# A change to a kernel

A Trainium2 kernel in raw Bass. Each change is traced through the code before it is run; then its result is given, and at the end why.

## The inputs

From the reference program:

~~~python
D_MODEL = 1024
BATCH = 1
SEQ = 256
DEPTH = 2
CTX_LEN = 256
GRID_W = 64
EPS = 1e-6
ROPE_BASE = 10000.0
Q_BLOCK = 128
MLA_HEADS = 4
MLA_Q_RANK = 256
MLA_KV_RANK = 128
MLA_NOPE_DIM = 128
MLA_ROPE_DIM = 64
MLA_V_DIM = 128
GLA_HEADS = 4
GLA_DK = 64
GLA_DV = 128
GLA_GATE_RANK = 16
GLA_TAU = 16.0
GLA_CHUNK = 64
DIFF_HEADS = 8
DIFF_DIM = 64
FFN_DIM = 2816
N_EXPERTS = 8
TOP_K = 2
EXPERT_DIM = 3584
MOE_BLOCK = 128
N_EVEN = (DEPTH + 1) // 2
N_ODD = DEPTH // 2
IN_A_SIZES = (MLA_Q_RANK, MLA_KV_RANK, MLA_ROPE_DIM,
              GLA_HEADS * GLA_DK, GLA_HEADS * GLA_DK, GLA_HEADS * GLA_DV, GLA_HEADS * GLA_DV,
              GLA_GATE_RANK, GLA_GATE_RANK)
IN_A_DIM = sum(IN_A_SIZES)
MIX_A_DIM = MLA_HEADS * MLA_V_DIM + GLA_HEADS * GLA_DV
MIX_C_DIM = DIFF_HEADS * 2 * DIFF_DIM
kernel_name = 'hybrid_mla_gla_diffattn_moe_dit'
~~~

The reference program's inputs, by name, type and shape:

~~~text
x: float32 [1, 256, 1024]
c: float32 [1, 1024]
ctx: float32 [1, 256, 1024]
c_ctx: float32 [1024]
w_mod: float32 [2, 1024, 6144]
b_mod: float32 [2, 6144]
g_pre_mix: float32 [2, 1024]
g_post_mix: float32 [2, 1024]
g_pre_ffn: float32 [2, 1024]
g_post_ffn: float32 [2, 1024]
w_in_a: float32 [1, 1024, 2016]
mla_g_q: float32 [1, 256]
mla_w_uq: float32 [1, 256, 768]
mla_g_kv: float32 [1, 128]
mla_w_ukv: float32 [1, 128, 1024]
gla_w_gate_f: float32 [1, 16, 256]
gla_b_gate_f: float32 [1, 256]
gla_w_gate_b: float32 [1, 16, 256]
gla_b_gate_b: float32 [1, 256]
gla_g_out: float32 [1, 128]
w_out_a: float32 [1, 1024, 1024]
w_qkv_c: float32 [1, 1024, 3072]
diff_lq1: float32 [1, 64]
diff_lk1: float32 [1, 64]
diff_lq2: float32 [1, 64]
diff_lk2: float32 [1, 64]
diff_g_out: float32 [1, 128]
w_out_c: float32 [1, 1024, 1024]
ffn_w_gate: float32 [1, 1024, 2816]
ffn_w_up: float32 [1, 1024, 2816]
ffn_w_down: float32 [1, 2816, 1024]
moe_w_router: float32 [1, 1024, 8]
moe_w_gate: float32 [1, 8, 1024, 3584]
moe_w_up: float32 [1, 8, 1024, 3584]
moe_w_down: float32 [1, 8, 3584, 1024]
~~~

## The kernel

This version passes the check below. Parts that the changes do not touch are left out, as marked.

~~~python
import math
from contextlib import ExitStack
import numpy as np
import concourse.bass as bass
from concourse import mybir
D, T_CTX, T_LAT = 1024, 256, 256
T = T_CTX + T_LAT
KT = D // 128
TT = T // 128
EPS = 1e-6
MLA_H, Q_RANK, KV_RANK, NOPE, ROPE, VD = 4, 256, 128, 128, 64, 128
MLA_SCALE = (NOPE + ROPE) ** -0.5
# ... lines 13 to 16 left out
DIFF_SCALE = DIFF_D ** -0.5
# ... lines 18 to 38 left out
PARAM, PARAM_W = columns(
# ... lines 40 to 45 stand in the diff
        split.append(len(pieces))
        linear(label, src, index, KT, c0, c1, last)
    def linear(label, src, index, rows, c0, c1, last):
        kmax = PIECE // (c1 - c0)
        n = -(-rows // kmax)
        step = -(-rows // n)
        where[label] = []
        for k0 in range(0, rows, step):
# ... lines 54 to 68 stand in the diff
    split_linear("gq", "w_in_a", 0, COLS_A["gq"], COLS_A["gk"], ("gq", 1))
# ... lines 70 to 82 left out
    tiles.extend(("qr", p) for p in range(2))
    tiles.extend(("kn", h) for h in range(4))
# ... lines 85 to 104 stand in the diff
        split_linear(("fu", n), "ffn_w_up", 0, 256 * n, 256 * n + 256, ("u", 2 * n + 1))
        tiles.extend([("g", 2 * n), ("g", 2 * n + 1), ("u", 2 * n), ("u", 2 * n + 1)])
# ... lines 107 to 114 stand in the diff
        tiles.extend([("qk", 2 * n), ("qk", 2 * n + 1)])
    for n in range(4):
        split_linear(("v1", n), "w_qkv_c", 0, 2048 + 256 * n, 2304 + 256 * n, ("v1", 3, n // 2))
# ... lines 118 to 127 stand in the diff
    tiles.extend([("pos", 0), ("pos", 1), "cnt"])
    return pieces, where, {name: i for i, name in enumerate(tiles)}, split
def pipelined(scores, probs, outs, units):
    steps = []
    for u in range(2):
        steps += scores(u)
    for u in range(units):
        if u + 2 < units:
            steps += scores(u + 2)
        if u % 2 == 0 and u:
            steps.append(outs(u // 2 - 1))
# ... lines 139 to 144 stand in the diff
    return pipelined(lambda u: [("s1", u), ("s2", u)], lambda u: ("dT", u), lambda g: ("do", g), DIFF_H * 2)
def expert_order():
    steps, at = [], 0
    for c in range(EC):
        for kind in "gu":
# ... lines 150 to 159 left out
def vector_order():
    after = {}
    for c in range(EC):
        before = piece_of("d", c - 1) + 1 if c else piece_of("u", 0) + 1
        after.setdefault(min(piece_of("u", c) + 3, PER_EXPERT - 1), []).append(("hidden", c))
        after.setdefault(min(before + 2, PER_EXPERT - 1), []).append(("transposed", c))
    steps = []
# ... lines 167 to 172 left out
def build(nc, stream, const_dram, param_dram, x_dram, out_dram):
# ... lines 174 to 178 left out
    with ctx:
        def sb(name, width, dt=f32):
            return ctx.enter_context(nc.sbuf_tensor(name, [128, width], dt))
        A_ = sb("AREA", 15360 + SPLITS * PIECE)
        area_end = nc.sbuf_base
        X_ = sb("X", KT * T)
        H_ = sb("H", KT * T)
# ... lines 186 to 190 left out
        MOD_ = sb("MOD", 2 * 48 * 2)
        COEF_ = sb("COEF", 2 * 4 * 16)
        SC_ = sb("SC", 16)
        SMALL = sb("SMALL", 64)
        STAT = sb("STAT", 96)
        MROW = sb("MROW", 512)
# ... lines 197 to 210 left out
        def view(t, start, *shape):
            n = int(np.prod(shape))
            v = t[:, start:start + n]
            if len(shape) == 2:
                v = v.rearrange("p (a b) -> p a b", b=shape[1])
            if len(shape) == 3:
                v = v.rearrange("p (a b c) -> p a b c", b=shape[1], c=shape[2])
            return v
        X, H = view(X_, 0, KT, T), view(H_, 0, KT, T)
        MOD = view(MOD_, 0, 2 * 48, 2)
        SC = view(SC_, 0, KT, 2)
        COEF = view(COEF_, 0, 8, 8, 2)
        def const(name):
            return C[:, CONST[name][0]:CONST[name][1]]
        def param(name, a=0, b=None):
            s, e = PARAM[name]
            return PR[:, s + a:(e if b is None else s + b)]
        IDENT, ONES, ROT = const("ident"), const("ones"), const("rot")
# ... lines 229 to 231 left out
        m0 = 8192
        CQ, CKV, KR = view(A_, m0, 2, T), A_[:, m0 + 1024:m0 + 1536], A_[:, m0 + 1536:m0 + 2048]
        QN, KN = view(A_, m0 + 2048, 4, T), view(A_, m0 + 4096, 4, T)
        QR, V = view(A_, m0 + 6144, 2, T), view(A_, m0 + 7168, TT, 512)
# ... lines 236 to 242 stand in the diff
        EX, AA = view(A_, m0 + 2048, 2, 2 * T), view(A_, m0 + 4096, 2, 2 * T)
        ATT = view(A_, m0 + 6144, 4, T)
# ... lines 245 to 275 left out
        def sem(name):
            if name not in made:
                made[name] = ctx.enter_context(nc.semaphore(name))
            return made[name]
# ... lines 280 to 282 left out
        def bank(name):
            return PS[:, tile_no[name] % BANKS, :]
        def wait_written(eng, name):
            eng.wait_ge(written, tile_no[name] + 1)
        def wait_drained(eng, name):
            eng.wait_ge(drained[tile_no[name] % BANKS], tile_no[name] // BANKS + 1)
        def drained_by(ins, name):
            ins.then_inc(drained[tile_no[name] % BANKS], 1)
# ... lines 291 to 298 left out
        def weight(label, kt):
            for n, k0, k1, cols in where[label]:
                if k0 <= kt < k1:
                    return slot(n)[:, (kt - k0) * cols:(kt - k0 + 1) * cols]
        def wait_weight(eng, label, kt):
            for n, k0, k1, cols in where[label]:
                if k0 == kt:
                    wait_piece(eng, n)
# ... lines 307 to 345 left out
        def _(pe):
            def claim(name):
                n = tile_no[name]
                if n >= BANKS:
                    pe.wait_ge(drained[n % BANKS], n // BANKS)
                return PS[:, n % BANKS, :]
            def done(ins, name):
                written_so_far[0] += 1
                assert tile_no[name] + 1 == written_so_far[0], name
                ins.then_inc(written, 1)
            written_so_far = [0]
            def mm(out, lhsT, rhs, start, stop):
                return nc.tensor.matmul(out, lhsT, rhs, start=start, stop=stop)
            def linear(name, label, cols, rhs, n, first, rows=KT, ready=None):
                b = claim(name)
                for kt in range(rows):
                    if first:
                        wait_weight(pe, label, kt)
                    if ready is not None:
                        ready(kt)
                    w = weight(label, kt)[:, cols[0]:cols[1]]
                    i = mm(b[0:cols[1] - cols[0], 0:n], w, rhs(kt), kt == 0, kt == rows - 1)
                done(i, name)
# ... lines 369 to 391 left out
            def split_token_major(stage, names, labels):
                bs = [claim(name) for name in names]
                for half, label in enumerate(labels):
                    wait_split(label)
                    for t, name in enumerate(names):
                        for kt in range(KT):
                            i = three(bs[t][:, 256 * half:256 * half + 256],
                                      split_x(stage, kt, 128 * t, 128 * t + 128), split_weight(label, kt, 0, 256),
# ... lines 400 to 423 stand in the diff
                    ready(k)
                    i = mm(b[:, 0:n], ONES, sq(k), k == 0, k == tiles - 1)
                done(i, name)
            def norm_sum(i, sq, n):
                sum_squares(("ss", i), sq, n, KT,
# ... lines 429 to 435 stand in the diff
                    pe.wait_ge(sem("h_ready"), KT * stage + kt + 1)
# ... lines 437 to 470 left out
            for t in range(TT):
                b = claim(("gx", t))
                for d in range(2):
# ... lines 474 to 479 stand in the diff
            for t in range(TT):
                wait_drained(pe, ("v", t))
            pe.wait_ge(sem("mla_roped"), 3)
            for kind, u in mla_steps():
# ... lines 484 to 496 left out
                else:
                    wait_drained(pe, ("pT", 2 * u))
                    wait_drained(pe, ("pT", 2 * u + 1))
# ... lines 500 to 524 left out
                wait_drained(pe, ("gk", m))
# ... lines 526 to 531 stand in the diff
                    for k in range(2):
# ... lines 533 to 535 left out
            for d in range(2):
                for lv in range(6):
                    pe.wait_ge(sem("level_ready"), 6 * d + lv + 1)
# ... lines 539 to 544 stand in the diff
            for d in range(2):
                for p in range(2):
                    for r in range(2):
                        b = claim(("U", d, p, r))
                        for t in range(TT):
                            for hh in range(2):
                                i = mm(b[64 * hh:64 * hh + 64, 128 * t:128 * t + 128],
                                       KHT[64 * r:64 * r + 64, TT * d + t, 128 * p + 64 * hh:128 * p + 64 * hh + 64],
# ... lines 553 to 558 stand in the diff
            for h in range(GLA_H):
# ... lines 560 to 579 left out
            for m in range(8):
                def y_ready(kt):
                    if kt < 4:
                        wait_drained(pe, ("o", 2 * kt + 1))
                    else:
# ... lines 585 to 593 stand in the diff
                    split_linear(1, ("f" + x, n), [((x, 2 * n + j), pair[j]) for j in range(2)], first=(x, n) == ("g", 0))
# ... lines 595 to 602 stand in the diff
                             first=n == QK_ORDER[0])
# ... lines 604 to 614 left out
            for kind, u in diff_steps():
# ... lines 616 to 627 left out
                else:
                    wait_drained(pe, ("dT", 2 * u))
                    wait_drained(pe, ("dT", 2 * u + 1))
                    b = claim(("do", u))
# ... lines 632 to 643 stand in the diff
                b = claim(("lg", t))
# ... lines 645 to 745 left out
        def _(act):
# ... lines 747 to 751 left out
            act.dma_start(C[:], const_dram).then_inc(sem("const_loaded"), 16)
# ... lines 753 to 765 stand in the diff
            def root_of(name, n, w):
                wait_written(act, name)
                root(bank(name)[:, 0:w], n)
            def squares(src, dst, lo, hi, ready=None):
                for j in range(4):
                    if ready is not None:
                        ready(j)
# ... lines 773 to 779 stand in the diff
                        act.wait_ge(sem("x_scaled"), 4 * stage + kt // 2 + 1)
                    for s in streams:
                        h = H[:, kt, 256 * s:256 * s + 256]
                        i = nc.scalar.activation(h, h, ACT.Identity, scale=COEF[:, 4 * layer + which, kt, s:s + 1],
                                                 bias=MOD[:, 48 * layer + 8 * seg + kt, s:s + 1])
# ... lines 785 to 789 left out
            def input_high(stage, kt):
                act.wait_ge(sem("h_ready"), KT * stage + kt + 1)
                nc.scalar.activation(HH[stage][:, kt, :], H[:, kt, :], ACT.Copy).then_inc(sem("h_hi"), 1)
            def split(k):
# ... lines 794 to 796 left out
                nc.scalar.activation(high(k)[:, 0:w], slot(split_pieces[k])[:, 0:w],
                                     ACT.Copy).then_inc(sem("high_made"), 1)
            def copy_out(name, dst, src=None, func=ACT.Copy, **kw):
                wait_written(act, name)
# ... lines 801 to 807 stand in the diff
# ... lines 808 to 816 left out
            drained_by(nc.scalar.activation(KR[64:128, :], bank("kr")[0:64, :], ACT.Copy), "kr")
# ... lines 818 to 839 left out
            def attend(steps):
                for kind, u in steps:
                    if kind == "s":
                        keys = (2 if u % TT < 2 else 4) * 128
                        act.wait_ge(sem("mla_max"), u + 1)
                        if u >= 3:
                            wait_written(act, ("pT", u - 3))
                        drained_by(nc.scalar.activation(PB[:, u % 3, 0:keys], bank(("s", u))[:, 0:keys], ACT.Exp,
                                                        bias=STAT[:, u:u + 1], scale=MLA_SCALE,
                                                        accum_out=STAT[:, 32 + u:33 + u]), ("s", u))
                    elif kind == "pT":
                        n = 2 if u % TT < 2 else 4
                        g, q = u // 2, u % 2
                        if g >= 2:
                            wait_written(act, ("o", g - 2))
                        copy_out(("pT", u), PT[:, g % 2, 0:n, 128 * q:128 * q + 128],
                                 bank(("pT", u))[:, 0:128 * n].rearrange("p (k q) -> p k q", q=128))
                    elif kind in ("s1", "s2"):
                        j = kind == "s2"
                        act.wait_ge(sem("diff_max"), 2 * u + j + 1)
                        if u >= 3:
                            wait_written(act, ("dT", u - 3))
                        drained_by(nc.scalar.activation((E2 if j else E1)[:, u % 3, :], bank((kind, u)), ACT.Exp,
                                                        bias=STAT[:, 16 * j + u:16 * j + u + 1], scale=DIFF_SCALE,
                                                        accum_out=STAT[:, 32 + 16 * j + u:33 + 16 * j + u]), (kind, u))
                    elif kind == "dT":
                        g, q = u // 2, u % 2
                        if g >= 2:
                            wait_written(act, ("do", g - 2))
                        copy_out(("dT", u), PT1[:, g % 2, :, 128 * q:128 * q + 128],
                                 bank(("dT", u)).rearrange("p (k q) -> p k q", q=128))
                    elif kind == "do":
# ... lines 872 to 882 stand in the diff
            for d in range(2):
# ... lines 884 to 889 left out
# ... lines 890 to 901 stand in the diff
# ... lines 902 to 906 left out
# ... lines 907 to 918 stand in the diff
# ... lines 919 to 921 left out
            for n in range(FT // 2):
                for m in (2 * n, 2 * n + 1):
                    wait_written(act, ("g", m))
                    drained_by(nc.scalar.activation(FF[:, m, :], bank(("g", m)), ACT.Silu), ("g", m))
# ... lines 926 to 930 left out
# ... lines 931 to 943 stand in the diff
            split(k0 + 2)
            for i, n in enumerate(QK_ORDER):
# ... lines 946 to 950 left out
# ... lines 951 to 956 stand in the diff
                copy_out(("yc", m), YO1[:, m, :], bank(("yc", m))[:, 0:256])
# ... lines 958 to 963 stand in the diff
# ... lines 964 to 969 left out
            def expert(e, blocks):
                def split(q):
# ... lines 972 to 975 left out
                    nc.scalar.activation(HI[:, q % SPLITS * PIECE:(q % SPLITS + 1) * PIECE], slot(n),
                                         ACT.Copy).then_inc(sem("hi_made"), 1)
# ... lines 978 to 980 left out
                nc.scalar.activation(XH[:, 0:1024 * blocks], banks(0, 2 * blocks), ACT.Copy).then_inc(sem("x_hi"), 1)
                for kind, c in vector_order():
# ... lines 983 to 992 left out
                    elif kind == "transposed":
                        act.wait_ge(sem("hidden_T"), EC * e + c + 1)
                        nc.scalar.activation(by_block(HTH, blocks), PS[:, 2:2 + blocks, :],
                                             ACT.Copy).then_inc(sem("ht_hi"), 1)
                act.wait_ge(sem("piece_used"), PER_EXPERT * e + PER_EXPERT)
                nc.scalar.activation(YS[:, 0:1024 * blocks], banks(4, 2 * blocks), ACT.Copy).then_inc(sem("y_copied"), 1)
# ... lines 999 to 1008 left out
        def _(dve):
            count = {}
            V_ = nc.vector
            def do(ins, name="dve_step"):
                count[name] = count.get(name, 0) + 1
                ins.then_inc(sem(name), 1)
                dve.wait_ge(sem(name), count[name])
# ... lines 1016 to 1036 stand in the diff
                drain(V_.reciprocal(out, bank(name)[:, 0:width]), name)
            def scaled(i, src, lo, hi, stage=None):
                w = hi - lo
                rstd(("ss", i), RST[:, 0:w], D, w)
                for j in range(4):
# ... lines 1042 to 1044 left out
                    V_.tensor_tensor(H[:, 2 * j:2 * j + 2, lo:hi], src[:, 2 * j:2 * j + 2, lo:hi],
                                     RST[:, 0:w].unsqueeze(1).to_broadcast([128, 2, w]),
                                     ALU.mult).then_inc(sem("x_scaled"), 1)
# ... lines 1048 to 1059 left out
            def residual(i, y, layer, which, streams, ready="x_ready"):
                w = 256 * len(streams)
                if i is not None:
                    rstd(("ss", i), RST[:, 0:w], D, w)
# ... lines 1064 to 1070 stand in the diff
                        ins = V_.scalar_tensor_tensor(x, y[:, kt, 256 * n:256 * n + 256],
# ... lines 1072 to 1078 left out
            for a, b, name, f in ((0, 2, "g_q", math.sqrt(Q_RANK)), (2, 3, "g_kv", math.sqrt(KV_RANK)),
                                  (3, 4, "g_gla", math.sqrt(DV)), (4, 5, "g_diff", math.sqrt(2 * DIFF_D) * (1.0 - LAM_INIT))):
                do(V_.tensor_scalar(SMALL[:, a:b], param(name), f, None, ALU.mult))
# ... lines 1082 to 1089 stand in the diff
                split(k)
# ... lines 1091 to 1097 left out
            for d, name in enumerate(("af", "ab")):
                wait_written(dve, name)
                drain(V_.tensor_copy(AF[0:16, d, :], bank(name)[0:16, :]), name)
            for p in range(2):
                wait_written(dve, ("qr", p))
                drain(V_.tensor_copy(QR[:, p, :], bank(("qr", p))), ("qr", p))
            for t in range(TT):
                wait_written(dve, ("v", t))
                drain(V_.tensor_copy(V[:, t, :], bank(("v", t))), ("v", t))
# ... lines 1107 to 1114 left out
            def attend(steps):
                for kind, u in steps:
                    if kind == "s":
                        keys = (2 if u % TT < 2 else 4) * 128
                        wait_written(dve, ("s", u))
                        do(V_.reduce_max(STAT[:, u:u + 1], bank(("s", u))[:, 0:keys], axis=AX.X))
                        do(V_.tensor_scalar(STAT[:, u:u + 1], STAT[:, u:u + 1], -MLA_SCALE, None, ALU.mult), "mla_max")
                    elif kind == "pT":
                        keys = (2 if u % TT < 2 else 4) * 128
                        wait_drained(dve, ("s", u))
                        do(V_.reciprocal(STAT[:, 32 + u:33 + u], STAT[:, 32 + u:33 + u]))
                        do(V_.tensor_scalar(PB[:, u % 3, 0:keys], PB[:, u % 3, 0:keys], STAT[:, 32 + u:33 + u], None,
                                            ALU.mult), "probs")
                    elif kind == "o":
                        wait_written(dve, ("o", u))
                        drain(V_.tensor_copy(H[:, u // 2, 256 * (u % 2):256 * (u % 2) + 256], bank(("o", u))[:, 0:256]),
                              ("o", u))
                    elif kind in ("s1", "s2"):
                        j = kind == "s2"
                        c = 16 * j + u
                        wait_written(dve, (kind, u))
                        do(V_.reduce_max(STAT[:, c:c + 1], bank((kind, u)), axis=AX.X))
                        do(V_.tensor_scalar(STAT[:, c:c + 1], STAT[:, c:c + 1], -DIFF_SCALE, None, ALU.mult), "diff_max")
                    elif kind == "dT":
                        wait_drained(dve, ("s1", u))
                        wait_drained(dve, ("s2", u))
                        do(V_.reciprocal(STAT[:, 32 + u:33 + u], STAT[:, 32 + u:33 + u]))
                        do(V_.reciprocal(STAT[:, 48 + u:49 + u], STAT[:, 48 + u:49 + u]))
                        do(V_.tensor_scalar(E2[:, u % 3, :], E2[:, u % 3, :], STAT[:, 48 + u:49 + u], SMALL[:, 10:11],
                                            ALU.mult, ALU.mult))
                        do(V_.scalar_tensor_tensor(E1[:, u % 3, :], E1[:, u % 3, :], STAT[:, 32 + u:33 + u],
                                                   E2[:, u % 3, :], ALU.mult, ALU.subtract), "diff_probs")
# ... lines 1147 to 1158 stand in the diff
                wait_written(dve, ("att", "diag", h))
                a = ATT[:, h, :].rearrange("p (c t) -> p c t", t=128)
                drained_by(V_.tensor_tensor(a, bank(("att", "diag", h)).rearrange("p (c t) -> p c t", t=128),
                                            const("diag2").unsqueeze(1).to_broadcast([128, TT, 128]), ALU.mult),
                           ("att", "diag", h))
            for h in range(GLA_H):
                wait_drained(dve, ("att", "diag", h))
# ... lines 1166 to 1185 left out
            def decayed(n):
                d, m = n // 6, LEVELS[n % 6]
                qh = 1 - d
                blocks = lambda a: a.rearrange("p (b u m) -> p b u m", u=2, m=m)
                dve.wait_ge(sem("level_exp"), n + 1)
                if n < 2:
                    for t in range(TT):
                        wait_written(dve, ("kT", n, t))
                else:
                    wait_written(dve, ("att", ((n - 2) // 6, (n - 2) % 6), 3))
                V_.tensor_tensor(blocks(AA[:, n % 2, :])[:, :, qh, :], blocks(EX[:, n % 2, :])[:, :, qh, :],
                                 blocks(A_[:, 0:1024])[:, :, qh, :], ALU.mult)
                do(V_.tensor_tensor(blocks(AA[:, n % 2, :])[:, :, 1 - qh, :], blocks(EX[:, n % 2, :])[:, :, 1 - qh, :],
                                    blocks(A_[:, 1024:2048])[:, :, 1 - qh, :], ALU.mult), "level_ready")
            def add_scores(n):
                mask = C[:, CONST["masks"][0] + 128 * n:CONST["masks"][0] + 128 * n + 128].bitcast(u32)
                for h in range(GLA_H):
                    name = ("att", (n // 6, n % 6), h)
                    wait_written(dve, name)
                    drained_by(V_.copy_predicated(ATT[:, h, :].rearrange("p (c t) -> p c t", t=128),
                                                  mask.unsqueeze(1).to_broadcast([128, TT, 128]),
                                                  bank(name).rearrange("p (c t) -> p c t", t=128)), name)
# ... lines 1208 to 1219 stand in the diff
                for p in range(2):
# ... lines 1221 to 1224 left out
                    for j, c in enumerate(left):
# ... lines 1226 to 1230 left out
                        else:
                            k = 64 + 16 * d + 8 * p + c
                            ins = V_.scalar_tensor_tensor(state(d, p, nxt), state(d, p, c), STAT[:, k:k + 1], u,
                                                          ALU.mult, ALU.add)
                        if lasts[c % 2] == c:
# ... lines 1236 to 1241 stand in the diff
            for h in range(GLA_H):
# ... lines 1243 to 1246 left out
                do(V_.tensor_tensor(y, y, GR[:, h, :], ALU.mult), "gla_out")
# ... lines 1248 to 1257 stand in the diff
            split(k0 + 1)
            split(k0 + 2)
            for n in range(FT // 2):
                if 2 * n + 3 < FT:
                    split(k0 + 2 * n + 3)
                for m in (2 * n, 2 * n + 1):
                    wait_written(dve, ("u", m))
                    wait_drained(dve, ("g", m))
# ... lines 1266 to 1276 stand in the diff
                split(k0 + k)
# ... lines 1278 to 1280 left out
            for n in range(2):
                for t in range(TT):
                    wait_written(dve, ("v1", t, n))
                    drained_by(V_.tensor_copy(V1[:, t, 512 * n:512 * n + 512], bank(("v1", t, n))), ("v1", t, n))
                if n == 0:
                    split(k0 + 11)
            for m in range(8):
                wait_written(dve, ("rot", m))
                s2 = const("sin").unsqueeze(1).to_broadcast([128, 2, 256])
                drain(V_.tensor_tensor(TMP[:].rearrange("p (a b) -> p a b", b=256),
                                       bank(("rot", m)).rearrange("p (a b) -> p a b", b=256), s2, ALU.mult), ("rot", m))
# ... lines 1292 to 1303 stand in the diff
            GATE, SPOS, CMP = view(RT, 80, 2, E), view(RT, 96, 2, E + 1), view(RT, 128, 8, 8)
            CMQ = view(RT, 192, 8, 8)
            for t in range(2):
                wait_written(dve, ("lg", t))
                drain(V_.tensor_copy(LG[:, t, :], bank(("lg", t))[:, 0:E]), ("lg", t))
# ... lines 1309 to 1429 left out
def kernel(**inputs):
# ... lines 1431 to 1439 left out
        for kind, c, _ in expert_order():
# ... lines 1441 to 1450 left out
    param = np.zeros((128, PARAM_W), np.float32)
    def put(name, v, rows=128):
# ... lines 1453 to 1468 left out
    args = [nc.dram_tensor(n, v.shape, _mybir.dt.float32, kind="ExternalInput").ap() for n, v in arrays.items()]
    args.append(nc.dram_tensor("out_dram", (D, T_LAT), _mybir.dt.float32, kind="ExternalOutput").ap())
# ... lines 1471 to 1473 left out
~~~

## The check

Each version is built for the chip and then run in the instruction-level simulator with its race detector on. The run must end, and the outputs must be finite and agree with the reference within bounds. A version can fail by a data race, a semaphore race, a deadlock, NaN or inf, wrong values, a read of memory that it has not written, or a refusal by the build. The simulator fills memory that was never written with NaN and refuses most reads of bytes that still belong to an earlier tile. The race detector takes semaphore waits and drains, with what follows from them, as order. Queue order serves between TensorE's matmuls and transposes, except in the row-tile case below; on another engine it does not order a compute instruction's write after an earlier compute instruction's read, whatever the distance. It also counts as data races, when nothing orders them, two engines on one PSUM bank and 32-partition quadrant, reads included; two matmuls from different row tiles of one tiling mode into one bank and quadrant; and two Pool instructions in which different Q7 cores both read or both write the same 16 partitions, the cores being counted from each operand's start partition. A wait on an engine's compute instruction covers its earlier compute instructions. Most reads of SBUF or PSUM bytes last written under another tensor's name are refused, padding included.

## Change 1, to the kernel above

~~~diff
--- before.py
+++ after.py
@@ -40,6 +40,9 @@
     ("c", 16), ("g_pre_mix", 16), ("g_post_mix", 16), ("g_pre_ffn", 16), ("g_post_ffn", 16),
     ("b_mod", 96), ("g_q", 2), ("g_kv", 1), ("g_gla", 1), ("g_diff", 1),
     ("lq1", 64), ("lk1", 64), ("lq2", 64), ("lk2", 64), ("router", 64), ("w_gate", 512), ("b_gate", 512))
+MOD_LEVELS = {1: 8, 3: 9, 5: 10, 7: 11, 9: 12}
+def mod_rows(g):
+    return [x for x in (g - 1, g) if (x == g - 1 and g not in (0, 4)) or (x == g and g in (3, 23))]
 def plan():
     pieces, where, tiles, split = [], {}, [], []
     def split_linear(label, src, index, c0, c1, last):
@@ -54,15 +57,12 @@
             k1 = min(k0 + step, rows)
             where[label].append((len(pieces), k0, k1, c1 - c0))
             pieces.append((src, index, k0, k1, c0, c1, last))
-    def mod(layer, chunks):
-        for n in chunks:
-            linear(("mod", layer, n), "w_mod", layer, KT, 512 * n, 512 * n + 512, ("mod", layer, n))
-            tiles.append(("mod", layer, n))
-            if n:
-                tiles.append(("modT", layer, n - 1))
-        if n == 11:
-            tiles.append(("modT", layer, n))
-    mod(0, range(12))
+    def mod(*chunks):
+        for g in chunks:
+            linear(("mod", g), "w_mod", g // 12, KT, g % 12 * 512, g % 12 * 512 + 512, ("mod", g))
+            tiles.append(("mod", g))
+            tiles.extend(("modT", x) for x in mod_rows(g))
+    mod(0, 1, 2, 3)
     tiles.append(("ss", 0))
     split_linear("cq", "w_in_a", 0, COLS_A["cq"], COLS_A["ckv"], ("cq", 1))
     split_linear("ckv", "w_in_a", 0, COLS_A["ckv"], COLS_A["gq"], "kr")
@@ -85,20 +85,27 @@
     tiles.extend(("v", t) for t in range(TT))
     tiles.extend([("rotq", 0), ("rotq", 1), "rotk"])
     tiles.extend(("gx", t) for t in range(TT))
+    mod(4, 5)
     tiles.extend(x for x in mla_steps())
     tiles.extend(("cum", d, k) for d in range(2) for k in range(2))
     tiles.extend(("att", "diag", h) for h in range(4))
-    tiles.extend(("kT", d, t) for d in range(2) for t in range(TT))
-    tiles.extend(("att", (d, lv), h) for d in range(2) for lv in range(6) for h in range(4))
+    for d in range(2):
+        mod(6 + d)
+        tiles.extend(("kT", d, t) for t in range(TT))
+    for n in range(12):
+        tiles.extend(("att", (n // 6, n % 6), h) for h in range(4))
+        if n in MOD_LEVELS:
+            mod(MOD_LEVELS[n])
     tiles.extend(("U", d, p, r) for d in range(2) for p in range(2) for r in range(2))
+    mod(13, 14)
     tiles.extend(("og", h) for h in range(4))
     tiles.extend(("ssg", h) for h in range(4))
     for n in range(2):
         linear(("out_a", n), "w_out_a", 0, KT, 512 * n, 512 * n + 512, ("ya", 4 * n + 3))
     tiles.extend(("ya", m) for m in range(8))
-    mod(1, range(0, 4))
+    mod(15)
     tiles.append(("ss", 1))
-    mod(1, range(4, 8))
+    mod(16, 17)
     tiles.append(("ss", 2))
     for n in range(FT // 2):
         split_linear(("fg", n), "ffn_w_gate", 0, 256 * n, 256 * n + 256, ("g", 2 * n + 1))
@@ -107,8 +114,9 @@
     for m in range(8):
         linear(("fd", m), "ffn_w_down", 0, FT, 128 * m, 128 * m + 128, ("yf", m))
         tiles.append(("yf", m))
-    mod(1, range(8, 12))
+    mod(18)
     tiles.append(("ss", 3))
+    mod(19, 20)
     tiles.append(("ss", 4))
     for n in QK_ORDER:
         split_linear(("qk", n), "w_qkv_c", 0, 256 * n, 256 * n + 256, ("qk", 2 * n + 1))
@@ -118,10 +126,12 @@
     tiles.extend(("v1", t, n) for n in range(2) for t in range(TT))
     tiles.extend(("rot", m) for m in range(8))
     tiles.extend(x for x in diff_steps())
+    mod(21, 22)
     for n in range(2):
         linear(("out_c", n), "w_out_c", 0, KT, 512 * n, 512 * n + 512, ("yc", 4 * n + 3))
     tiles.extend(("ssd", h) for h in range(8))
     tiles.extend(("yc", m) for m in range(8))
+    mod(23)
     tiles.extend([("ss", 5), ("ss", 6)])
     tiles.extend([("lg", 0), ("lg", 1)])
     tiles.extend(("ht", t, n) for t in range(2) for n in range(2))
@@ -139,6 +149,15 @@
         steps.append(probs(u))
     steps.append(outs(units // 2 - 1))
     return steps
+def vector_steps(steps):
+    late, out = [], []
+    for kind, u in steps:
+        if kind in ("pT", "dT") or (kind in ("s", "s1", "s2") and u < 2):
+            out += [(kind, u)] + late
+            late = []
+        else:
+            late.append((kind, u))
+    return out + late
 def mla_steps():
     return pipelined(lambda u: [("s", u)], lambda u: ("pT", u), lambda g: ("o", g), MLA_H * TT)
 def diff_steps():
@@ -236,7 +255,7 @@
         PB = view(A_, m0 + 9216, 3, 512)
         PT = view(A_, m0 + 10752, 2, 4, 256)
         AF = view(A_, m0 + 10752, 2, T)
-        LE = view(A_, m0 + 2048, TT, 512)
+        LE = view(H_, 4 * T, TT, 512)
         SQ0 = view(A_, 0, KT, T)
         SQM = view(A_, 19968, 3, T)
         CUM = view(A_, m0, 4, T)
@@ -400,24 +419,20 @@
                                       kt == 0, kt == KT - 1)
                         if half:
                             done(i, name)
-            def mod(layer, chunks):
-                def rows(n):
-                    wait_drained(pe, ("mod", layer, n))
-                    b = claim(("modT", layer, n))
-                    for j in range(4):
-                        i = nc.tensor.transpose(b[:, 2 * j:2 * j + 2], MROW[0:2, 128 * j:128 * j + 128],
-                                                IDENT[0:2, 0:2])
-                    done(i, ("modT", layer, n))
-                for n in chunks:
-                    b = claim(("mod", layer, n))
+            def mod(*chunks):
+                for g in chunks:
+                    b = claim(("mod", g))
                     for kt in range(KT):
-                        wait_weight(pe, ("mod", layer, n), kt)
-                        i = mm(b[0:2, :], SC[:, kt, :], weight(("mod", layer, n), kt), kt == 0, kt == KT - 1)
-                    done(i, ("mod", layer, n))
-                    if n:
-                        rows(n - 1)
-                if n == 11:
-                    rows(n)
+                        wait_weight(pe, ("mod", g), kt)
+                        i = mm(b[0:2, :], SC[:, kt, :], weight(("mod", g), kt), kt == 0, kt == KT - 1)
+                    done(i, ("mod", g))
+                    for x in mod_rows(g):
+                        wait_drained(pe, ("mod", x))
+                        b = claim(("modT", x))
+                        for j in range(4):
+                            i = nc.tensor.transpose(b[:, 2 * j:2 * j + 2], MROW[0:2, 128 * j:128 * j + 128],
+                                                    IDENT[0:2, 0:2])
+                        done(i, ("modT", x))
             def sum_squares(name, sq, n, tiles, ready):
                 b = claim(name)
                 for k in range(tiles):
@@ -429,7 +444,7 @@
                             lambda k: pe.wait_ge(sem("squares"), 4 * i + k // 2 + 1) if k % 2 == 0 else None)
             pe.wait_ge(sem("silu_c"), 1)
             pe.wait_ge(sem("const_loaded"), 16)
-            mod(0, range(12))
+            mod(0, 1, 2, 3)
             norm_sum(0, lambda k: SQ0[:, k, :], T)
             def h_ready(stage):
                 def ready(kt):
@@ -474,6 +489,7 @@
                     i = mm(b[:, 256 * d:256 * d + 256], AF[0:16, d, 128 * t:128 * t + 128],
                            param("w_gate", 256 * d, 256 * d + 256)[0:16, :], True, True)
                 done(i, ("gx", t))
+            mod(4, 5)
             for h in range(MLA_H):
                 wait_drained(pe, ("kn", h))
                 wait_drained(pe, ("qn", h))
@@ -526,6 +542,7 @@
             for h in range(GLA_H):
                 pairs(("att", "diag", h), gk, gq)
             for d in range(2):
+                mod(6 + d)
                 pe.wait_ge(sem("decayed_keys"), d + 1)
                 for t in range(TT):
                     b = claim(("kT", d, t))
@@ -539,6 +556,8 @@
                     for h in range(GLA_H):
                         a = AA[:, lv % 2, :]
                         pairs(("att", (d, lv), h), a, a)
+                    if 6 * d + lv in MOD_LEVELS:
+                        mod(MOD_LEVELS[6 * d + lv])
             for d in range(2):
                 for t in range(TT):
                     wait_drained(pe, ("kT", d, t))
@@ -553,6 +572,7 @@
                                        GV[64 * r:64 * r + 64, t, 128 * (2 * p + hh):128 * (2 * p + hh) + 128],
                                        True, True)
                         done(i, ("U", d, p, r))
+            mod(13, 14)
             for h in range(GLA_H):
                 wait_drained(pe, ("att", (1, 5), h))
             pe.wait_ge(sem("decayed_queries"), 2)
@@ -585,9 +605,9 @@
                         pe.wait_ge(sem("gla_out"), kt - 3)
                 linear(("ya", m), ("out_a", m // 4), (128 * (m % 4), 128 * (m % 4) + 128), hx, T, m % 4 == 0,
                        ready=y_ready if m == 0 else None)
-            mod(1, range(0, 4))
+            mod(15)
             norm_sum(1, lambda k: SQY[:, k, :], T)
-            mod(1, range(4, 8))
+            mod(16, 17)
             norm_sum(2, lambda k: SQY[:, k, :], T)
             for n in range(FT // 2):
                 for x in "gu":
@@ -595,8 +615,9 @@
             for m in range(8):
                 linear(("yf", m), ("fd", m), (0, 128), lambda k: FF[:, k, :], T, True, rows=FT,
                        ready=(lambda k: wait_drained(pe, ("u", k))) if m == 0 else None)
-            mod(1, range(8, 12))
+            mod(18)
             norm_sum(3, lambda k: SQY[:, k, :], T)
+            mod(19, 20)
             norm_sum(4, lambda k: SQY[:, k, :], T)
             for n in QK_ORDER:
                 split_linear(2, ("qk", n), [(("qk", 2 * n + j), pair[j]) for j in range(2)], 0 if n >= 4 else T_CTX,
@@ -632,12 +653,14 @@
                     for k in range(TT):
                         i = mm(b[:, 0:256], V1[:, k, 128 * u:128 * u + 128], PT1[:, u % 2, k, :], k == 0, k == 3)
                     done(i, ("do", u))
+            mod(21, 22)
             for h in range(DIFF_H):
                 sum_squares(("ssd", h), lambda k: SQD[:, h, :], 256, 1,
                             lambda k: pe.wait_ge(sem("diff_squares"), h + 1))
             for m in range(8):
                 linear(("yc", m), ("out_c", m // 4), (128 * (m % 4), 128 * (m % 4) + 128), hl, 256, m % 4 == 0,
                        ready=(lambda k: pe.wait_ge(sem("diff_out"), k + 1)) if m == 0 else None)
+            mod(23)
             norm_sum(5, lambda k: SQ1[:, k, :], 256)
             norm_sum(6, lambda k: SQ1[:, k, :], 256)
             for t in range(2):
@@ -753,13 +776,12 @@
             act.dma_start(X, x_dram.rearrange("(k p) t -> p k t", p=128)).then_inc(sem("x_loaded"), 16)
             act.wait_ge(sem("param_loaded"), 16)
             nc.scalar.activation(SC_[:], param("c"), ACT.Silu).then_inc(sem("silu_c"), 1)
-            def mod(layer, chunks):
-                for n in chunks:
-                    wait_written(act, ("mod", layer, n))
-                    if n or layer:
-                        wait_written(act, ("modT", layer, n - 1) if n else ("modT", 0, 11))
-                    drained_by(nc.scalar.activation(MROW[0:2, :], bank(("mod", layer, n))[0:2, :], ACT.Copy),
-                               ("mod", layer, n))
+            def mod(*chunks):
+                for g in chunks:
+                    wait_written(act, ("mod", g))
+                    if g:
+                        wait_written(act, ("modT", g - 1))
+                    drained_by(nc.scalar.activation(MROW[0:2, :], bank(("mod", g))[0:2, :], ACT.Copy), ("mod", g))
             def root(out, n):
                 k = 5 + (D, Q_RANK, 2 * DIFF_D).index(n)
                 nc.scalar.activation(out, out, ACT.Sqrt, bias=SMALL[:, k:k + 1]).then_inc(sem("rooted"), 1)
@@ -773,7 +795,7 @@
                     nc.scalar.activation(dst[:, 2 * j:2 * j + 2, :], src[:, 2 * j:2 * j + 2, lo:hi],
                                          ACT.Square).then_inc(sem("squares"), 1)
             def modulate(layer, which, stage, streams):
-                act.wait_ge(sem("coefs"), layer + 1)
+                act.wait_ge(sem("coefs"), {(0, 0): 1, (0, 2): 2, (1, 0): 3, (1, 2): 5}[layer, which])
                 seg = 0 if which == 0 else 3
                 for kt in range(KT):
                     if kt % 2 == 0:
@@ -801,7 +823,7 @@
                 drained_by(nc.scalar.activation(dst, bank(name) if src is None else src, func, **kw), name)
             act.wait_ge(sem("x_loaded"), 16)
             squares(X, SQ0, 0, T)
-            mod(0, range(12))
+            mod(0, 1, 2, 3)
             act.wait_ge(sem("eps_ready"), 3)
             split(0)
             root_of(("ss", 0), D, T)
@@ -872,11 +894,12 @@
                         wait_written(act, ("do", u))
                         nc.scalar.activation(SQD[:, u, :], bank(("do", u))[:, 0:256],
                                              ACT.Square).then_inc(sem("diff_squares"), 1)
-            attend(mla_steps())
             act.wait_ge(sem("gate_abs"), 1)
             act_do("act_gate", LE, LE, ACT.Exp)
             act.wait_ge(sem("gate_plus"), 1)
             act_do("act_gate", LE, LE, ACT.Ln)
+            mod(4, 5)
+            attend(mla_steps())
             for d in range(2):
                 for k in range(2):
                     copy_out(("cum", d, k), CUM[:, 2 * d + k, :])
@@ -890,12 +913,18 @@
                 edge = 63 if d == 0 else 0
                 nc.scalar.activation(STAT[:, 64 + 16 * d:80 + 16 * d].rearrange("p (k c) -> p k c", c=8),
                                      CUM[:, 2 * d:2 * d + 2, edge::CHUNK], ACT.Exp).then_inc(sem("chunk_decay"), 1)
+            mod(6)
             for t in range(2 * TT):
+                if t == TT:
+                    mod(7)
                 name = ("kT", t // TT, t % TT)
                 copy_out(name, KHT[:, t, :], bank(name)[:, 0:256])
             for n in range(12):
                 act.wait_ge(sem("level_exponents"), n + 1)
                 nc.scalar.activation(EX[:, n % 2, :], EX[:, n % 2, :], ACT.Exp).then_inc(sem("level_exp"), 1)
+                if n - 2 in MOD_LEVELS:
+                    mod(MOD_LEVELS[n - 2])
+            mod(13, 14)
             for h in range(GLA_H):
                 wait_written(act, ("og", h))
                 nc.scalar.activation(EX[:, h // 2, T * (h % 2):T * (h % 2) + T], bank(("og", h)),
@@ -907,12 +936,12 @@
             for m in range(8):
                 wait_drained(act, ("ya", m))
             squares(YO, SQY, 0, T)
-            mod(1, range(0, 4))
+            mod(15)
             root_of(("ss", 1), D, T)
             def x_ready(base):
                 return lambda j: act.wait_ge(sem("x_ready"), base + 2 * j + 2)
             squares(X, SQY, 0, T, x_ready(0))
-            mod(1, range(4, 8))
+            mod(16, 17)
             k0 = STAGE_PIECES[1][0]
             split(k0)
             root_of(("ss", 2), D, T)
@@ -931,13 +960,14 @@
             for m in range(8):
                 wait_drained(act, ("yf", m))
             squares(YO, SQY, 0, T)
-            mod(1, range(8, 12))
+            mod(18)
             act.wait_ge(sem("lam_logits"), 1)
             act_do("lam_exp", SMALL[:, 8:10], SMALL[:, 8:10], ACT.Exp)
             root_of(("ss", 3), D, T)
             k0 = STAGE_PIECES[2][0]
             split(k0)
             squares(X, SQY, 0, T, x_ready(8))
+            mod(19, 20)
             root_of(("ss", 4), D, T)
             modulate(1, 0, 2, (0, 1))
             split(k0 + 1)
@@ -951,6 +981,7 @@
                 split(k0 + i + 3)
             split(k0 + 11)
             attend(diff_steps())
+            mod(21, 22)
             for h in range(DIFF_H):
                 root_of(("ssd", h), 2 * DIFF_D, 256)
             for m in range(8):
@@ -958,6 +989,7 @@
             for m in range(8):
                 wait_drained(act, ("yc", m))
             squares(YO1, SQ1, 0, 256)
+            mod(23)
             root_of(("ss", 5), D, 256)
             squares(X, SQ1, T_CTX, T, x_ready(16))
             root_of(("ss", 6), D, 256)
@@ -1016,21 +1048,22 @@
             def drain(ins, name):
                 drained_by(ins, name)
                 wait_drained(dve, name)
-            def mod(layer, chunks):
-                for n in chunks:
-                    wait_written(dve, ("modT", layer, n))
-                    b = bank(("modT", layer, n))[:, 0:8].rearrange("p (m s) -> p m s", s=2)
-                    bias = param("b_mod", 48 * layer + 4 * n, 48 * layer + 4 * n + 4).unsqueeze(2)
-                    drain(V_.tensor_tensor(MOD[:, 48 * layer + 4 * n:48 * layer + 4 * n + 4, :], b,
-                                           bias.to_broadcast([128, 4, 2]), ALU.add), ("modT", layer, n))
-            def coefs(layer):
-                for which, (seg, gain, one) in enumerate(((1, "g_pre_mix", 1.0), (2, "g_post_mix", 0.0),
-                                                          (4, "g_pre_ffn", 1.0), (5, "g_post_ffn", 0.0))):
-                    c = COEF[:, 4 * layer + which, :, :]
+            def mod(*chunks):
+                for g in chunks:
+                    wait_written(dve, ("modT", g))
+                    b = bank(("modT", g))[:, 0:8].rearrange("p (m s) -> p m s", s=2)
+                    bias = param("b_mod", 4 * g, 4 * g + 4).unsqueeze(2)
+                    drain(V_.tensor_tensor(MOD[:, 4 * g:4 * g + 4, :], b, bias.to_broadcast([128, 4, 2]), ALU.add),
+                          ("modT", g))
+            def coefs(layer, *which):
+                for w in which:
+                    seg, gain, one = ((1, "g_pre_mix", 1.0), (2, "g_post_mix", 0.0),
+                                      (4, "g_pre_ffn", 1.0), (5, "g_post_ffn", 0.0))[w]
+                    c = COEF[:, 4 * layer + w, :, :]
                     m = MOD[:, 48 * layer + 8 * seg:48 * layer + 8 * seg + 8, :]
                     g = param(gain, 8 * layer, 8 * layer + 8).unsqueeze(2).to_broadcast([128, 8, 2])
                     do(V_.tensor_scalar(c, m, one, math.sqrt(D), ALU.add, ALU.mult))
-                    do(V_.tensor_tensor(c, c, g, ALU.mult), "dve_step" if which < 3 else "coefs")
+                    do(V_.tensor_tensor(c, c, g, ALU.mult), "coefs" if w == which[-1] else "dve_step")
             def rstd(name, out, n, width):
                 count["rooted"] = count.get("rooted", 0) + 1
                 dve.wait_ge(sem("rooted"), count["rooted"])
@@ -1064,7 +1097,6 @@
                 for j in range(4):
                     do(V_.tensor_tensor(y[:, 2 * j:2 * j + 2, 0:w], y[:, 2 * j:2 * j + 2, 0:w],
                                         RST[:, 0:w].unsqueeze(1).to_broadcast([128, 2, w]), ALU.mult))
-                dve.wait_ge(sem("coefs"), layer + 1)
                 for kt in range(KT):
                     for n, s in enumerate(streams):
                         x = X[:, kt, 256 * s:256 * s + 256]
@@ -1082,8 +1114,8 @@
             for j, (a, b) in enumerate((("lq1", "lk1"), ("lq2", "lk2"))):
                 do(V_.tensor_tensor(TMP[:, 0:64], param(a), param(b), ALU.mult))
                 do(V_.reduce_sum(SMALL[:, 8 + j:9 + j], TMP[:, 0:64], axis=AX.X), ("dve_step", "lam_logits")[j])
-            mod(0, range(12))
-            coefs(0)
+            mod(0, 1, 2, 3)
+            coefs(0, 0)
             split(0)
             scaled(0, X, 0, T, 0)
             for k in range(1, 6):
@@ -1147,12 +1179,13 @@
                     elif kind == "do":
                         dve.wait_ge(sem("diff_squares"), u + 1)
                         drain(V_.tensor_copy(OD[:, u, :], bank(("do", u))[:, 0:256]), ("do", u))
-            attend(mla_steps())
             do(V_.scalar_tensor_tensor(LE, LX, -1.0, LX, ALU.mult, ALU.min), "gate_abs")
             dve.wait_ge(sem("act_gate"), 1)
             do(V_.tensor_scalar(LE, LE, 1.0, None, ALU.add), "gate_plus")
             dve.wait_ge(sem("act_gate"), 2)
             do(V_.scalar_tensor_tensor(LX, LX, 0.0, LE, ALU.min, ALU.subtract), "log_decays")
+            mod(4)
+            attend(vector_steps(mla_steps()))
             def cum_of(d, k):
                 return CUM[:, 2 * d + k, :].rearrange("p (c i) -> p c i", i=CHUNK)
             for h in range(GLA_H):
@@ -1208,12 +1241,19 @@
                 for h in range(GLA_H):
                     wait_drained(dve, ("att", (n // 6, n % 6), h))
             exponents(0)
+            mod(5)
             exponents(1)
+            mod(6)
+            decayed(0)
             for n in range(12):
-                decayed(n)
+                if n + 1 < 12:
+                    decayed(n + 1)
                 if n + 2 < 12:
                     exponents(n + 2)
                 add_scores(n)
+                if n in MOD_LEVELS:
+                    mod(MOD_LEVELS[n] - 1)
+            coefs(0, 1, 2, 3)
             for d in range(2):
                 dve.wait_ge(sem("chunk_decay"), d + 1)
             for d in range(2):
@@ -1236,6 +1276,7 @@
                             drain(ins, name)
                         else:
                             do(ins, "states_step")
+            mod(12, 13)
             for h in range(GLA_H):
                 dve.wait_ge(sem("gla_squares"), h + 1)
                 drain(V_.tensor_copy(AA[:, h // 2, T * (h % 2):T * (h % 2) + T], bank(("og", h))), ("og", h))
@@ -1248,10 +1289,11 @@
             def after_drained(names):
                 for x in names:
                     wait_drained(dve, x)
-            mod(1, range(0, 3))
+            mod(14)
             after_drained([("ya", m) for m in range(8)])
             residual(1, YO, 0, 1, (0, 1))
-            mod(1, range(3, 7))
+            mod(15, 16)
+            coefs(1, 0)
             k0 = STAGE_PIECES[1][0]
             split(k0)
             scaled(2, X, 0, T, 1)
@@ -1266,11 +1308,11 @@
                     drain(V_.tensor_tensor(FF[:, m, :], FF[:, m, :], bank(("u", m)), ALU.mult), ("u", m))
                 if 2 * n + 4 < FT:
                     split(k0 + 2 * n + 4)
-            mod(1, range(7, 12))
-            coefs(1)
+            mod(17)
             after_drained([("yf", m) for m in range(8)])
             residual(3, YO, 0, 3, (0, 1))
             k0 = STAGE_PIECES[2][0]
+            mod(18, 19)
             split(k0)
             scaled(4, X, 0, T, 2)
             for k in range(1, 11):
@@ -1292,12 +1334,16 @@
                 for j, x in enumerate((Q1[:, m, :], K1[:, m, T_CTX:T])):
                     do(V_.tensor_tensor(x, x, const("cos"), ALU.mult))
                     do(V_.tensor_tensor(x, x, TMP[:, 256 * j:256 * j + 256], ALU.add), ("dve_step", "diff_roped")[j])
-            attend(diff_steps())
+            attend(vector_steps(diff_steps()))
+            mod(20, 21)
+            coefs(1, 1)
             for h in range(DIFF_H):
                 rstd(("ssd", h), RST[:, 0:256], 2 * DIFF_D, 256)
                 do(V_.scalar_tensor_tensor(H[:, h, T_CTX:T], OD[:, h, :], SMALL[:, 4:5], RST[:, 0:256], ALU.mult,
                                            ALU.mult), "diff_out")
             after_drained([("yc", m) for m in range(8)])
+            mod(22, 23)
+            coefs(1, 2, 3)
             residual(5, YO1, 1, 1, (1,))
             scaled(6, X, T_CTX, T)
             LG, RK, SEL = view(RT, 0, 2, E), view(RT, 48, 2, E), view(RT, 64, 2, E)
~~~

### Trace

1. Hunks in order.
   - Constants: `MOD_LEVELS`, `mod_rows` new.
   - `plan()`: the 24 chunks get a global index g. Tiles `("mod", g)` and `("modT", x)` spread from the start to before `("ss", 5)`.
   - `vector_steps`: a new attention order for VectorE only.
   - `LE`: moves from `A_` m0+2048 to `H_` columns 4T..8T.
   - PE: `mod(*chunks)` and its call places.
   - ACT: `mod`, the `coefs` thresholds in `modulate`, gate activations before `attend`, `mod` calls.
   - VectorE: `mod`, `coefs(layer, *which)`, the `coefs` wait dropped from `residual`, gate arithmetic before attention, `decayed(n + 1)` ahead of `add_scores(n)`.

2. Does each chunk get one transpose tile, in the same order in plan and PE?
   - `mod_rows`: g=0 gives [], 1 [0], 2 [1], 3 [2,3], 4 [], 5 [4], 6 [5], ..., 22 [21], 23 [22,23]. All 24 appear once.
   - PE emits mod 4, mod 5, modT 4 after gx; mod 6, modT 5 before kT of d=0; mod 7, modT 6 before kT of d=1; 8 to 12 after levels 1, 3, 5, 7, 9; 13, 14 after U; 15, 16, 17 around ss 1; 18 before ss 3; 19, 20 before ss 4; 21, 22 after diff; 23 before ss 5.
   - The plan lists the same places, so `assert tile_no[name] + 1 == written_so_far[0]` holds. `4 * g` equals the old `48 * layer + 4 * n`, and `g // 12`, `g % 12` select the same weights.
   - The tile total is still 24+24, so bank numbers from `("ss", 5)` on are unchanged.

3. Can MROW be overwritten early? ACT's chunk g waits for `("modT", g - 1)`, and PE's transpose of x waits `wait_drained(pe, ("mod", x))`. For g=3: modT 2 is written, ACT copies 3, then modT 3 runs. For g=4, ACT waits for modT 3. Both directions are held.

4. Does VectorE drain every modT, and are COEF and MOD ready?
   - Drains: 0-3, 4, 5, 6, then `MOD_LEVELS[n] - 1` = 7..11, then 12,13; 14; 15,16; 17; 18,19; 20,21; 22,23. Complete and ascending.
   - `coefs(0, 0)` needs chunks 2,3. `coefs(0,1,2,3)` needs 4,5 and 8..11, drained by n=9. `coefs(1,0)` needs 14,15. `coefs(1,1)` needs 16,17. `coefs(1,2,3)` needs 20..23. All are drained before.
   - The semaphore reaches 1,2,3,4,5 in that order; `modulate` waits 1, 2, 3, 5. Its bias chunks (0,1; 6,7; 12,13; 18,19) are drained before those counts.
   - `residual` loses its wait, but each `do` in `coefs` waits on VectorE itself, and every `residual` (0,1), (0,3), (1,1), (1,3) follows its `coefs`.

5. Is the new LE place free?
   - It is H rows 4..7. Their stage 0 readers on PE come before gx; VectorE's gate input LX derives from gx, whose writing covers PE's earlier instructions. ACT's `input_high` reads precede PE through `h_hi`.
   - During attention VectorE's `o` writes `H[:, u // 2, ...]`, u up to 7, so rows 0..3 only. LE is dead after `log_decays`, before attention.
   - Gate handshakes: gate_abs, ACT Exp, gate_plus, ACT Ln, log_decays, the same chain in the same order on both engines, with no attention tile needed. LX's definition is left out, but it already lived across attention.

6. Can `vector_steps` deadlock?
   - MLA on VectorE: s0 s1 pT0 s2 pT1 s3 pT2 s4 o0 pT3 s5 ...; PE and ACT: s0 s1 s2 pT0 s3 pT1 s4 o0 pT2.
   - pT0 needs only ACT's s0. ACT's s2 waits mla_max 3, which follows pT0's arithmetic. pT2 needs ACT's s2, enabled by then. s4 needs PE past pT1, whose probs are 2. o0 needs ACT's pT1 after s3, enabled by mla_max 4.
   - Middle: pT4 needs ACT s4, mla_max 5 given; s6 and o1 need ACT pT3 after s5, mla_max 6 given before pT4. Last: pT14, o6, pT15, o7.
   - With banks counted from s0=0, pT2 is 8 and needs s0; o1 is 12 and needs s3: both drained. The line counts `mla_max` and `probs` stay ascending.
   - Diff: do0 is tile 12 and needs s1 of u=2, drained after its maxima. ACT squares do0 after its u=4 exponentials, enabled by VectorE's u=4 maxima, which precede do0. No cycle.

7. Does the level loop cycle?
   - Numbers from mod 6=0: modT5 1, kT0 2-5, mod7 6, modT6 7, kT1 8-11, att0 12-15, att1 16-19, mod8 20, modT7 21.
   - kT1's second tile needs modT5 drained: VectorE `mod(5)` precedes the wait in `decayed`. att0 h3 needs modT6: `mod(6)` precedes `decayed(0)`.
   - VectorE n=1: `decayed(2)`, `exponents(3)`, add 1, `mod(7)`. modT7 needs tile 13 (add 0) and mod 7 drained: met. ACT does exp 3, then mod 8, so `decayed(3)` has its count before ACT waits on PE.
   - n=9 repeats: exp 11, then mod 12; VectorE drains 11.
   - AA: `decayed(n+1)` waits for att n-1 h3, the last reader of that half. EX: `exponents(n+2)` follows the completed `decayed(n)`. The body of `exponents` is left out, but EX indexing by n % 2 is visible in ACT.

8. Later order and the weight ring.
   - ACT now splits stage 2's k0 before squares(X) and mod 19, 20. Could its piece be stuck behind those weights? The pieces' `last` tiles are mod 19 and 20. PE writes both without ACT's later work: modT18 needs only mod 18, already copied. Only modT19 waits, after mod 20. No cycle.
   - mod 13/14: the states drain U on VectorE before `mod(12, 13)`, and ACT copies 13, 14 before og. mod 21/22 follow `attend` on both. mod 23 follows yc drains; modT23 needs ACT's copy, placed before root 5.

9. Legality and banks: PE writes `b[0:2]` and transposes as before; VectorE reads one PSUM tensor. The Trainium skill (PSUM page) says two engines on one bank and quadrant collide; each bank's tile is claimed only after its `drained` count, and in `mod` ACT and VectorE touch different tiles, `("mod", g)` and `("modT", g)`.

10. No fault is found. The riskiest access is LE over H rows 4..7, closed by the gx dependence and by `o` writing rows 0..3 only; the next is the VectorE attention order, closed by the counts in step 6. What remains is left-out text such as `exponents`. The forecast is a pass.

Verdict before the run: it passes the check (chance of passing: 85 in 100).

### Result

The version passed the check.

## Why change 1 passed

A near version deadlocked:

~~~text
DeadlockException: Deadlock detected!
simulate(): machine quiescent with 6 timeline(s) still parked — deadlock:
  Core 0: ACT waits for DVE, DVE waits for ACT.
  The program has branches, so an instruction said to be still to come may never run.
  Core 0: ACT is stuck at I-7667 (EventSemaphore, just before kernel.py:886): diff_max (Sem177) is 8 and must be >= 9. DVE I-9740 (TensorScalarPtr, kernel.py:1171) would add 1, but comes 8 instructions after I-9725, where DVE is stuck; 23 more instructions would add to it.
[cut]
~~~

From that version to this one:

~~~diff
--- before.py
+++ after.py
@@ -153,12 +153,10 @@
     late, out = [], []
     for kind, u in steps:
-        if kind in ("s", "s1", "s2") and u >= 2:
+        if kind in ("pT", "dT") or (kind in ("s", "s1", "s2") and u < 2):
+            out += [(kind, u)] + late
+            late = []
+        else:
             late.append((kind, u))
-        else:
-            out.append((kind, u))
-            if kind in ("pT", "dT"):
-                out += late
-                late = []
-    return out
+    return out + late
 def mla_steps():
     return pipelined(lambda u: [("s", u)], lambda u: ("pT", u), lambda g: ("o", g), MLA_H * TT)
~~~

The place that could most easily have broken is VectorE's attention order against ACT's unchanged one. In `diff_steps()` the third unit pair gives scores of u=4, then `do` 0, then `dT` 2. ACT follows that: it exponentiates u=4 after waiting `act.wait_ge(sem("diff_max"), 2 * u + j + 1)`, which is 9 for its first half, and only afterwards squares `do` 0 into `diff_squares`. VectorE's `do` step begins with `dve.wait_ge(sem("diff_squares"), u + 1)`. So VectorE must give the u=4 maxima before `do` 0.

The near version held back only `s`, `s1` and `s2` with u >= 2 and sent `do` straight out. VectorE then ran dT0, scores 2, dT1, scores 3, do0, dT2, scores 4. It had given 8 maxima (u=0..3, two each) and waited for `diff_squares`, while ACT waited for the ninth. The message shows this: `diff_max` is 8 and must be 9, ACT waits for DVE and DVE for ACT. DVE's I-9725 is likely that `diff_squares` wait; the message as cut does not name it.

The passing lines `else: late.append((kind, u))` hold back `do` as well, so it stays behind the scores that precede it. MLA's `o` on VectorE waits for PE's tile, which needs ACT's copies of its two `pT` tiles; ACT makes those before the exponentials of the scores just ahead of `o`, so there is no such cycle. The rule comes from the code: waits on two in-order queues must not cross.

On a chip. No chip run of this version is shown, and a pass in the simulator leaves that open.

The trace in hindsight. The forecast was right. Step 6 decided it, with "enabled by VectorE's u=4 maxima, which precede do0", the exact order the near version broke. Its tile numbers recount with eight banks: o1 is 12 against s3 at 4, and do0 is 12 against `s1` of u=2 at 4. Step 7's 9, 15 and 21 against 1, 7 and 13 also hold. One clause of step 6 is too strong: it says that s6 needs ACT's pT3, but VectorE's s6 waits for PE's s6 tile, number 11, whose bank needs only tile 3, `pT` 0, drained, and no printed line ties it to ACT's pT3 copy; only o1 needs that copy. The slip asks for more than is needed, so the conclusion stands. Step 5 rested partly on left-out lines (LX, the stage 0 readers of H), and step 7 on the unseen body of `exponents`. The pass settles both doubts for the simulator.

To carry over. When one engine's step list is reordered while another's stays, check every step that waits for the other engine, outputs as well as scores: list what that engine must have received before it signals, and confirm the reordered list gives it earlier.
